# A change to a kernel

A Trainium2 kernel in Tile. Each change is traced through the code before it is run; then its result is given, and at the end why.

## The inputs

From the reference program:

~~~python
D_MODEL = 1024
BATCH = 1
SEQ = 1024
DEPTH = 2
CHUNK = 64
N_META = 16
N_MIXERS = 2
N_FOX = (DEPTH + 1) // 2
N_RWKV = DEPTH // 2
D_INNER = D_MODEL
FOX_HEAD_DIM = 64
FOX_HEADS = D_INNER // FOX_HEAD_DIM
Q_BLOCK = 128
FOX_IN = 4 * D_INNER + FOX_HEADS
RWKV_HEAD = 64
RWKV_HEADS = D_INNER // RWKV_HEAD
LORA_W = 64
LORA_A = 64
RWKV_IN = 4 * D_INNER + LORA_W + LORA_A
NORM_EPS = 1e-6
GN_EPS = 64e-5
DECAY_SCALE = math.exp(-0.5)
kernel_name = 'fox_rwkv7_meta_hybrid'
_drawn_inputs = setup_inputs
def setup_inputs(seed: int = 0) -> dict:
    key = jax.random.key(seed)
    ks = jax.random.split(key, 20)
    f32 = jnp.float32
    D = D_MODEL
    nrm = lambda kk, shape, s: jax.random.normal(kk, shape, f32) * s
    return {
        'x': nrm(ks[0], (BATCH, SEQ, D), 1.0),
        'meta_tokens': nrm(ks[1], (N_META, D), 1.0),
        'norm_pre': 1.0 + nrm(ks[2], (DEPTH, D), 0.02),
        'norm_post': 1.0 + nrm(ks[3], (DEPTH, D), 0.02),
        'fox_w_in': nrm(ks[4], (N_FOX, D, FOX_IN), D ** -0.5),
        'fox_b_f': jax.random.uniform(ks[5], (N_FOX, FOX_HEADS), f32, 1.0, 5.0),
        'fox_w_out': nrm(ks[6], (N_FOX, D_INNER, D), D_INNER ** -0.5),
        'rwkv_w_in': nrm(ks[7], (N_RWKV, D, RWKV_IN), D ** -0.5),
        'rwkv_mu': jax.random.uniform(ks[8], (N_RWKV, RWKV_IN), f32, 0.0, 1.0),
        'rwkv_w0': -0.5 + nrm(ks[9], (N_RWKV, D_INNER), 0.5),
        'rwkv_w_up': nrm(ks[10], (N_RWKV, LORA_W, D_INNER), 0.5 * LORA_W ** -0.5),
        'rwkv_a0': nrm(ks[11], (N_RWKV, D_INNER), 0.1),
        'rwkv_a_up': nrm(ks[12], (N_RWKV, LORA_A, D_INNER), 0.5 * LORA_A ** -0.5),
        'rwkv_k_k': 0.85 + nrm(ks[13], (N_RWKV, D_INNER), 0.05),
        'rwkv_k_a': 1.0 + nrm(ks[14], (N_RWKV, D_INNER), 0.05),
        'rwkv_r_k': nrm(ks[15], (N_RWKV, RWKV_HEADS, RWKV_HEAD), 0.1),
        'rwkv_ln_w': 1.0 + nrm(ks[16], (N_RWKV, D_INNER), 0.02),
        'rwkv_ln_b': nrm(ks[17], (N_RWKV, D_INNER), 0.02),
        'rwkv_w_out': nrm(ks[18], (N_RWKV, D_INNER, D), D_INNER ** -0.5),
    }
def setup_inputs(seed=0):
    import zlib
    import numpy as np
    out = dict(_drawn_inputs(seed))
    spreads = {}
    factors = {}
    for name, (base, spread) in spreads.items():
        noise = np.random.default_rng([zlib.crc32(name.encode()), seed]).standard_normal(out[name].shape)
        drawn = base * np.exp(spread * noise) if base else spread * noise
        out[name] = __import__('jax').numpy.asarray(drawn.astype(out[name].dtype))
    for name, factor in factors.items():
        out[name] = (out[name] * factor).astype(out[name].dtype)
    return out
~~~

## The kernel

This version passes the check below. Parts that the changes do not touch are left out, as marked.

~~~python
import math
from contextlib import ExitStack
import concourse.bass as bass
import concourse.tile as tile
from concourse import mybir
from concourse._compat import with_exitstack
from concourse.masks import make_identity
F32 = mybir.dt.float32
F32R = mybir.dt.float32r
AF = mybir.ActivationFunctionType
ALU = mybir.AluOpType
AX = mybir.AxisListType
PSUM = bass.MemoryType.PSUM
P = 128
D = 1024
KT = D // P
META = 16
SEQ = 1024
L = SEQ + META
NT = (L + P - 1) // P
LP = NT * P
NH = 16
HD = 64
NP = NH // 2
NORM_EPS = 1e-6
GN_EPS = 64e-5
DECAY = math.exp(-0.5)
NEG = -1.0e30
FCH = ((0, 384), (384, 384), (768, 272))
HV = ((0, 528, 48, ((0, 5), (5, 4))), (528, 512, 0, ((0, 4), (4, 4))))
MB = 5
MC = 9
LAG = 2
QCH = ((0, 256), (256, 256), (512, 256), (768, 272))
def drive(*streams):
    live = [[g, float(total), 0.0] for g, total in streams if g is not None]
    while live:
        live.sort(key=lambda s: s[2] / s[1])
        s = live[0]
        try:
            next(s[0])
            s[2] += 1
        except StopIteration:
            live.pop(0)
def seq(*gens):
    for g in gens:
        yield from g
def run(*gens):
    for _ in seq(*gens):
        pass
@with_exitstack
def fox_rwkv_kernel(
# ... lines 53 to 56 left out
    rwkv_k_a, rwkv_r_k, rwkv_ln_w, rwkv_ln_b, rwkv_w_out,
    out, dbg=None,
):
    nc = tc.nc
    pe, act, dve, pool, sp = nc.tensor, nc.scalar, nc.vector, nc.gpsimd, nc.sync
    dram = ctx.enter_context(tc.tile_pool(name="dram", bufs=1, space=bass.MemoryType.DRAM))
    h1_dram = dram.tile([L, D], F32, tag="h1", name="h1")
    zf_dram = dram.tile([NP, P, L], F32, tag="zf", name="zf")
    zr_dram = dram.tile([NP, P, SEQ], F32, tag="zr", name="zr")
    const = ctx.enter_context(tc.tile_pool(name="const", bufs=1, reuse_waits="tile"))
    ident = const.tile([P, P], F32, tag="ident", name="ident")
    make_identity(nc, ident)
    act.preload_act_table_set("natural_log_exp_and_others")
    eps_t = const.tile([P, 1], F32, tag="eps", name="eps")
    pool.memset(eps_t, NORM_EPS)
    ones = const.tile([P, P], F32, tag="ones", name="ones")
    pool.memset(ones, 1.0)
    zeros = const.tile([P, P], F32, tag="zeros", name="zeros")
    pool.memset(zeros, 0.0)
    wp = ctx.enter_context(tc.tile_pool(name="w", bufs=2, reuse_waits="tile"))
    def tok(i):
        return min(P, L - i * P)
    def rstd_of(pool_, ss, n, tag):
        r = pool_.tile([P, 1], F32, tag=tag, name=tag)
        act.activation(r[:n], ss[:n], AF.Ln, bias=eps_t[:n], scale=1.0 / D)
        act.activation(r[:n], r[:n], AF.Exp, scale=-0.5)
        return r
    def u_tile(tiles, banks, small, h, n, gB, parts):
        sq, un = tiles
        ss = small.tile([P, 1], F32, tag="ss", name="ss")
# ... lines 87 to 89 left out
        for half in range(2):
            pt = banks[half]()
            for j in range(4):
                k = half * 4 + j
                pe.transpose(pt[:, j, :n], un[:n, k * P : (k + 1) * P], ident[:n, :n])
            ks = slice(half * 4, half * 4 + 4)
            for a, b, dst in parts:
                hi, lo = dst(0, ks), dst(1, ks)
                act.activation(hi, pt[:, :, a:b], AF.Copy)
                dve.tensor_tensor(out=lo, in0=pt[:, :, a:b], in1=hi.bitcast(F32), op=ALU.subtract)
    def bcast_row(row_ap):
        return row_ap.partition_broadcast(P)
    def load_w(w_in, col, name):
        hi = wp.tile([P, KT, P], F32R, tag="whi", name="whi")
        lo = wp.tile([P, KT, P], F32R, tag="wlo", name="wlo")
        wv = w_in[0, :, col : col + P].rearrange("(k p) f -> p k f", p=P)
        for k0 in range(0, KT, 4):
            ks = slice(k0, k0 + 4)
            raw = wp.tile([P, 4, P], F32, tag="wraw", name="wraw")
            sp.dma_start(raw, wv[:, ks, :])
            act.activation(hi[:, ks, :], raw, AF.Copy)
            pool.tensor_tensor(out=lo[:, ks, :], in0=raw, in1=hi[:, ks, :].bitcast(F32), op=ALU.subtract)
        return hi, lo
    def proj_chunk(ps, w, u, cols, width):
        hi, lo = w
        n = 0
        for a, b in ((hi, u[0]), (hi, u[1]), (lo, u[0])):
            for k in range(KT):
                pe.matmul(ps[:, :width], a[:, k, :], b[:, k, cols : cols + width], start=n == 0, stop=n == 3 * KT - 1)
                n += 1
                if n % 6 == 0:
                    yield
    fx = ExitStack()
    fps = ctx.enter_context(ExitStack())
    pj = fps.enter_context(tc.tile_pool(name="fpj", bufs=2, space=PSUM, reuse_waits="tile"))
    pst = fps.enter_context(tc.tile_pool(name="fst", bufs=2, space=PSUM, reuse_waits="tile"))
    pmx = fps.enter_context(tc.tile_pool(name="fmx", bufs=1, space=PSUM, reuse_waits="tile"))
    pmisc = fps.enter_context(tc.tile_pool(name="fms", bufs=1, space=PSUM, reuse_waits="tile"))
    up = fx.enter_context(tc.tile_pool(name="u", bufs=1, reuse_waits="tile"))
    fset = fx.enter_context(tc.tile_pool(name="fset", bufs=1, reuse_waits="tile"))
    vp = fx.enter_context(tc.tile_pool(name="fv", bufs=3, reuse_waits="tile"))
    ep = fx.enter_context(tc.tile_pool(name="fe", bufs=LAG + 1, reuse_waits="tile"))
    sp2 = fx.enter_context(tc.tile_pool(name="fs", bufs=2, reuse_waits="tile"))
    uF = [up.tile([P, KT, L], F32R, tag=f"u{n}", name=f"u{n}") for n in ("hi", "lo")]
    NS = 4
    QX, QY, KX, KY = [None] * NS, [None] * NS, [None] * NS, [None] * NS
    def set_tile(nm, s, dt=F32R):
        return fset.tile([P, LP], dt, tag=f"{nm}{s}", name=f"{nm}{s}")
    rows2 = fset.tile([P, 1], F32, tag="rows2", name="rows2")
    pool.affine_select(out=rows2, in_=ones[:, 0:1], pattern=[[0, 1]], compare_op=ALU.is_ge, fill=0.0,
                       base=-66, channel_multiplier=1)
    cmask = fset.tile([P, P], F32, tag="cmask", name="cmask")
    pool.affine_select(out=cmask, in_=zeros, pattern=[[-1, P]], compare_op=ALU.is_ge, fill=NEG,
                       base=0, channel_multiplier=1)
    def head_set(s):
        QX[s], QY[s], KX[s], KY[s] = (set_tile(nm, s) for nm in ("qx", "qy", "kx", "ky"))
        act.activation(QX[s][64:68, :], ones[64:68, 0:1].to_broadcast([4, LP]), AF.Copy)
        dve.tensor_copy(KX[s][64:68, :], rows2[64:68, :].to_broadcast([4, LP]))
        dve.tensor_copy(QX[s][0:64, L:LP], zeros[0:64, : LP - L])
        dve.tensor_copy(KX[s][0:64, L:LP], zeros[0:64, : LP - L])
        dve.tensor_copy(KY[s][:, L:LP], zeros[:, : LP - L])
    gB = set_tile("ky", 3, F32)[:, :D]
    act.dma_start(gB, bcast_row(norm_pre[0]))
    for i in range(NT):
        n = tok(i)
        h = set_tile(("qx", "qy", "kx")[i % 3], 2, F32)[:, :D]
        if i == 0:
            sp.dma_start(h[:META], meta_tokens)
            sp.dma_start(h[META:P], x[0, 0 : P - META])
        else:
            sp.dma_start(h[:n], x[0, i * P - META : i * P - META + n])
        banks = (lambda: pst.tile([P, 4, P], F32, tag="st", name="tp"),
                 lambda: pmisc.tile([P, 4, P], F32, tag="pv", name="tp", bufs=2))
        tiles = (set_tile("ky", 2, F32)[:, :D], set_tile(("qx", "qy")[i % 2], 3, F32)[:, :D])
        u_tile(tiles, banks, sp2, h, n, gB, [(0, n, lambda q, ks, c=slice(i * P, i * P + n): uF[q][:, ks, c])])
    bf = fset.tile([NH, 1], F32, tag="bf", name="bf")
    act.dma_start(bf, fox_b_f[0].rearrange("(p o) -> p o", o=1))
    cb_dram = dram.tile([NH, 2, L], F32, tag="cb", name="cb")
    w = (wp.tile([P, KT, P], F32R, tag="whi", name="whi"), wp.tile([P, KT, P], F32R, tag="wlo", name="wlo"))
    wv = fox_w_in[0, :, 4 * D : 4 * D + NH].rearrange("(k p) f -> p k f", p=P)
    for k0 in range(0, KT, 4):
        ks = slice(k0, k0 + 4)
        raw = wp.tile([P, 4, P], F32, tag="wraw", name="wraw")
        pool.memset(raw, 0.0)
        sp.dma_start(raw[:, :, :NH], wv[:, ks, :])
        act.activation(w[0][:, ks, :], raw, AF.Copy)
        pool.tensor_tensor(out=w[1][:, ks, :], in0=raw, in1=w[0][:, ks, :].bitcast(F32), op=ALU.subtract)
    xb = vp.tile([P, NT, P], F32R, tag="vv", name="xb").rearrange("p a b -> p (a b)").bitcast(F32)[:NH, :L]
    for c0, cw in FCH:
        ps = pj.tile([P, 512], F32, tag="pj", name="pj")
        run(proj_chunk(ps, w, uF, c0, cw))
        dve.tensor_scalar(out=xb[:, c0 : c0 + cw], in0=ps[:NH, :cw], scalar1=bf, scalar2=None, op0=ALU.add)
    e = sp2.tile([P, L], F32, tag="zb", name="lf")[:NH, :]
    dve.scalar_tensor_tensor(out=e, in0=xb, scalar=-1.0, in1=xb, op0=ALU.mult, op1=ALU.min)
    act.activation(e, e, AF.Exp)
    act.activation(e, e, AF.Ln, bias=1.0)
    dve.tensor_scalar(out=xb, in0=xb, scalar1=0.0, scalar2=None, op0=ALU.min)
    dve.tensor_tensor(out=e, in0=e, in1=xb, op=ALU.subtract)
    one_r = sp2.tile([P, L], F32, tag="zb", name="one_r")[:NH, :]
    dve.memset(one_r, 1.0)
    dve.tensor_tensor_scan(out=xb, data0=one_r, data1=e, initial=0.0, op0=ALU.mult, op1=ALU.add)
    cbs = [vp.tile([P, NT, P], F32R, tag="vv", name="cb").rearrange("p a b -> p (a b)")[:NH, :L] for _ in range(2)]
    dve.tensor_copy(cbs[0], xb)
    dve.tensor_tensor(out=cbs[1], in0=xb, in1=cbs[0].bitcast(F32), op=ALU.subtract)
    for r in range(2):
        sp.dma_start(cb_dram[:, r, :], cbs[r].bitcast(F32))
    VV, ZB = {}, {}
    def proj_v(p):
        w = load_w(fox_w_in, 2 * D + p * P, "v")
        for hh in range(2):
            VV[2 * p + hh] = vp.tile([P, NT, P], F32R, tag="vv", name="vv")
        for c0, cw in FCH:
            ps = pj.tile([P, 512], F32, tag="pj", name="pj")
            yield from proj_chunk(ps, w, uF, c0, cw)
            vt = sp2.tile([P, 3 * P], F32, tag="vt", name="vt")
            if cw < 3 * P:
                pool.memset(vt[:, cw:], 0.0)
            act.activation(vt[:, :cw], ps[:, :cw], AF.Copy)
            pt = pj.tile([P, 4, P], F32, tag="pj", name="vtp")
            for j in range(3):
                pe.transpose(pt[:, j, :], vt[:, j * P : (j + 1) * P], ident)
            gs = slice(c0 // P, c0 // P + 3)
            for hh in range(2):
                vv = VV[2 * p + hh]
                src = pt[:, :3, hh * HD : (hh + 1) * HD]
                hi, lo = vv[:, gs, hh * HD : (hh + 1) * HD], vv[:, gs, HD - hh * HD : P - hh * HD]
                act.activation(hi, src, AF.Copy)
                dve.tensor_tensor(out=lo, in0=src, in1=hi.bitcast(F32), op=ALU.subtract)
    def proj_g(p):
        w = load_w(fox_w_in, 3 * D + p * P, "g")
        for c0, cw in FCH:
            ps = pj.tile([P, 512], F32, tag="pj", name="pj")
            yield from proj_chunk(ps, w, uF, c0, cw)
            s = sp2.tile([P, 3 * P], F32, tag="sg", name="sg")[:, :cw]
            act.activation(s, ps[:, :cw], AF.Exp, scale=-1.0)
            act.activation(s, s, AF.Ln, bias=1.0)
            act.activation(s, s, AF.Exp, scale=-1.0)
            dve.tensor_tensor(out=s, in0=ps[:, :cw], in1=s, op=ALU.mult)
            pool.tensor_tensor(out=s, in0=s, in1=ZB[p][:, c0 : c0 + cw], op=ALU.mult)
            sp.dma_start(zf_dram[p, :, c0 : c0 + cw], s)
    def proj_k(p):
        sets = [(2 * p + hh) % NS for hh in range(2)]
        w = load_w(fox_w_in, D + p * P, "k")
        for c0, cw in FCH:
            ps = pj.tile([P, 512], F32, tag="pj", name="pj")
            yield from proj_chunk(ps, w, uF, c0, cw)
            c = slice(c0, c0 + cw)
            for hh, s in enumerate(sets):
                src = ps[hh * HD : (hh + 1) * HD, :cw]
                act.activation(KX[s][0:64, c], src, AF.Copy)
                act.activation(KY[s][64:128, c], src, AF.Copy)
                dve.tensor_tensor(out=KY[s][0:64, c], in0=src, in1=KX[s][0:64, c].bitcast(F32), op=ALU.subtract)
        for hh, s in enumerate(sets):
            sp.dma_start(KX[s][64:66, :L].bitcast(F32), cb_dram[2 * p + hh])
    def proj_q(p):
        sets = [(2 * p + hh) % NS for hh in range(2)]
        w = load_w(fox_w_in, p * P, "q")
        for c0, cw in FCH:
            ps = pj.tile([P, 512], F32, tag="pj", name="pj")
            yield from proj_chunk(ps, w, uF, c0, cw)
            c = slice(c0, c0 + cw)
            for hh, s in enumerate(sets):
                src = ps[hh * HD : (hh + 1) * HD, :cw]
                act.activation(QX[s][0:64, c], src, AF.Copy, scale=0.125)
                act.activation(QY[s][0:64, c], src, AF.Copy, scale=0.125)
                dve.scalar_tensor_tensor(out=QY[s][64:128, c], in0=src, scalar=0.125,
                                         in1=QX[s][0:64, c].bitcast(F32), op0=ALU.mult, op1=ALU.subtract)
    def head_max(h):
        s = h % NS
        qx, kx = QX[s], KX[s]
        off = sp2.tile([P, 3, NT], F32, tag="off", name="off")
        mx = sp2.tile([P, NT], F32, tag="mx", name="mx")
        junk = sp2.tile([P, P], F32, tag="jk", name="jk")
        for qt in range(NT):
            wd = min(L, (qt + 1) * P)
            d0 = qt * P
            lhs = qx[0:66, d0 : d0 + P]
            for j, n0 in enumerate(range(0, wd, 512)):
                n1 = min(wd, n0 + 512)
                ps = pmx.tile([P, 512], F32, tag="mx", name="psmx")
                pe.matmul(ps[:, : n1 - n0], lhs, kx[0:66, n0:n1], start=True, stop=True)
                o1 = min(n1, d0) - n0
                if o1:
                    dve.tensor_reduce(out=off[:, j, qt : qt + 1], in_=ps[:, :o1], axis=AX.X, op=ALU.max)
                if n1 > d0:
                    dw = wd - d0
                    dve.tensor_tensor_reduce(out=junk[:, :dw], in0=ps[:, o1 : o1 + dw], in1=cmask[:, :dw], scale=1.0,
                                             scalar=off[:, j, qt : qt + 1] if o1 else -3.0e38,
                                             op0=ALU.add, op1=ALU.max, accum_out=mx[:, qt : qt + 1])
                yield
        dve.tensor_tensor(out=mx[:, 4:], in0=mx[:, 4:], in1=off[:, 0, 4:], op=ALU.max)
        dve.tensor_tensor(out=mx[:, 8:], in0=mx[:, 8:], in1=off[:, 1, 8:], op=ALU.max)
        pt = pmx.tile([P, 512], F32, tag="mx", name="pmt")
        pe.transpose(pt[:NT, :P], mx, ident)
        mr = sp2.tile([NT, 2, P], F32R, tag="mr", name="mr")
        act.activation(mr[:, 0, :], pt[:NT, :P], AF.Copy, scale=-1.0)
        dve.scalar_tensor_tensor(out=mr[:, 1, :], in0=pt[:NT, :P], scalar=-1.0, in1=mr[:, 0, :].bitcast(F32),
                                 op0=ALU.mult, op1=ALU.subtract)
        for r in range(2):
            sp.dma_start(qx[66 + r : 67 + r, :].bitcast(F32), mr[:, r, :].bitcast(F32))
    def head_main(h):
        s = h % NS
        p, hh = divmod(h, 2)
        qx, qy, kx, ky = QX[s], QY[s], KX[s], KY[s]
        if hh == 0:
            ZB[p] = sp2.tile([P, L], F32, tag="zb", name="zb")
        r0 = hh * HD
        rs = slice(r0, r0 + HD)
        os_ = slice(HD - r0, P - r0)
        def scores(c, kt):
            q0, qw = c["q0"], c["qw"]
            kn = min(P, L - kt * P)
            o = max(0, kt * P - q0)
            w = qw - o
            cs = slice(q0 + o, q0 + qw)
            ks = slice(kt * P, kt * P + P)
            ps = pst.tile([P, 512], F32, tag="st", name="st")
            pe.matmul(ps[:, :w], ky[:, ks], qy[:, cs], start=True, stop=False)
            pe.matmul(ps[:, :w], kx[0:68, ks], qx[0:68, cs], start=False, stop=True)
            if kt == 0:
                c["acc"] = sp2.tile([P, 272], F32, tag="acc", name="acc")
            acc = c["acc"]
            ex = ep.tile([P, 272], F32, tag="ex", name="ex") if kt else acc
            eh = ep.tile([P, 272], F32R, tag="eh", name="eh")
            el = ep.tile([P, 272], F32R, tag="el", name="el")
            act.activation(ex[:kn, :w], ps[:kn, :w], AF.Exp)
            if kt * P < q0:
                act.activation(eh[:kn, :w], ex[:kn, :w], AF.Copy)
            else:
                dw = min(P, w)
                pool.affine_select(out=ex[:kn, :dw], in_=ex[:kn, :dw], pattern=[[1, dw]],
                                   compare_op=ALU.is_ge, fill=0.0, base=0, channel_multiplier=-1)
                dve.tensor_copy(eh[:kn, :w], ex[:kn, :w])
            dve.tensor_tensor(out=el[:kn, :w], in0=ex[:kn, :w], in1=eh[:kn, :w].bitcast(F32), op=ALU.subtract)
            if kt:
                pool.tensor_tensor(out=acc[:kn, o:qw], in0=acc[:kn, o:qw], in1=ex[:kn, :w], op=ALU.add)
            return eh, el, kn, o, w
        def values(c, kt, eh, el, kn, o, w):
            q0, qw, nk = c["q0"], c["qw"], c["nk"]
            if kt == 0:
                c["po"] = pmisc.tile([P, 512], F32, tag="pv", name="pv", bufs=2)
            po = c["po"]
            for n, e in enumerate((eh, el)):
                pe.matmul(po[:, o:qw], VV[h][:kn, kt, :], e[:kn, :w],
                          start=kt == 0 and n == 0, stop=kt == nk - 1 and n == 1)
        def finish(c):
            q0, qw, po = c["q0"], c["qw"], c["po"]
            pl = pmisc.tile([P, 512], F32, tag="ms", name="ms")
            pe.matmul(pl[:, :qw], ones, c["acc"][:, :qw], start=True, stop=True)
            rl = sp2.tile([P, 272], F32, tag="rl", name="rl")
            act.activation(rl[rs, :qw], pl[rs, :qw], AF.Ln)
            act.activation(rl[rs, :qw], rl[rs, :qw], AF.Exp, scale=-1.0)
            ol = sp2.tile([P, 272], F32, tag="ol", name="ol")
            act.activation(ol[rs, :qw], po[os_, :qw], AF.Copy)
            dve.tensor_tensor(out=ol[rs, :qw], in0=po[rs, :qw], in1=ol[rs, :qw], op=ALU.add)
            dve.tensor_tensor(out=ZB[p][rs, q0 : q0 + qw], in0=ol[rs, :qw], in1=rl[rs, :qw], op=ALU.mult)
        late = []
        for q0, qw in QCH:
            c = dict(q0=q0, qw=qw, nk=min(NT, (q0 + qw + P - 1) // P))
            for kt in range(c["nk"]):
                r = scores(c, kt)
                late.append(lambda c=c, kt=kt, r=r: values(c, kt, *r))
                if kt == c["nk"] - 1:
                    late[-1] = lambda c=c, kt=kt, r=r: (values(c, kt, *r), finish(c))
                if len(late) > LAG:
                    late.pop(0)()
                yield
        for f in late:
            f()
# ... lines 359 to 361 left out
    MAIN, MAX, PROJ = 21, 14, 12
    drive((head_max(0), MAX), (proj_v(0), PROJ))
    head_set(2)
    head_set(3)
    for p in range(NP):
        last = p == NP - 1
        a = (seq(proj_k(p + 1), proj_q(p + 1)), 2 * PROJ) if not last else (proj_g(p - 1), PROJ)
        drive((head_main(2 * p), MAIN), (head_max(2 * p + 1), MAX), a)
        if last:
            drive((head_main(2 * p + 1), MAIN), (proj_g(p), PROJ))
        else:
            b = (seq(proj_v(p + 1), proj_g(p - 1)), 2 * PROJ) if p else (proj_v(p + 1), PROJ)
            drive((head_main(2 * p + 1), MAIN), (head_max(2 * p + 2), MAX), b)
    fx.close()
    upool = ctx.enter_context(tc.tile_pool(name="ur", bufs=1, side="right", reuse_waits="tile"))
    UW = HV[0][1] + 2
    uR = [upool.tile([P, KT, UW], F32R, tag=f"r{n}", name=f"r{n}") for n in ("hi", "lo")]
    T1 = HV[1][0] - 1
    u2_dram = dram.tile([2, P, KT, L - T1], F32, tag="u2", name="u2")
    for t in uR:
        dve.tensor_copy(t[:, :, 0:1], zeros[:, :KT].rearrange("p (k o) -> p k o", o=1))
    def load_wo(wo, raw_of, src):
        whi = wo.tile([P, KT, D], F32R, tag="whi", name="wohi")
        wlo = wo.tile([P, KT, D], F32R, tag="wlo", name="wolo")
        for k in range(KT):
            raw = raw_of()
            sp.dma_start(raw, src[k * P : (k + 1) * P, :])
            act.activation(whi[:, k, :], raw, AF.Copy)
            dve.tensor_tensor(out=wlo[:, k, :], in0=raw, in1=whi[:, k, :].bitcast(F32), op=ALU.subtract)
        return whi, wlo
    def out_proj(halves, zhi, zlo, whi, wlo):
        for half, ps in enumerate(halves):
            cs = slice(half * 512, half * 512 + 512)
            m = 0
            for a, b in ((zhi, whi), (zhi, wlo), (zlo, whi)):
                for k in range(KT):
                    pe.matmul(ps, a[:, k, :], b[:, k, cs], start=m == 0, stop=m == 3 * KT - 1)
                    m += 1
    def post_norm(small, halves, jk, h, n, gpost):
        ss = small.tile([P, 2], F32, tag="ss2", name="ss2")
        for half, ps in enumerate(halves):
            act.activation(jk[:n, :512], ps[:n], AF.Square, accum_out=ss[:n, half : half + 1])
        dve.tensor_tensor(out=ss[:n, 0:1], in0=ss[:n, 0:1], in1=ss[:n, 1:2], op=ALU.add)
        r = rstd_of(small, ss[:, 0:1], n, "rstd2")
        for half, ps in enumerate(halves):
            cs = slice(half * 512, half * 512 + 512)
            dve.scalar_tensor_tensor(out=jk[:n, cs], in0=ps[:n], scalar=r[:n], in1=gpost[:n, cs], op0=ALU.mult, op1=ALU.mult)
        pool.tensor_tensor(out=h[:n], in0=h[:n], in1=jk[:n], op=ALU.add)
    with ExitStack() as fo:
        wo = fo.enter_context(tc.tile_pool(name="wo", bufs=1, reuse_waits="tile"))
        t2 = fo.enter_context(tc.tile_pool(name="t2", bufs=2, reuse_waits="tile"))
        whi, wlo = load_wo(wo, lambda: t2.tile([P, D], F32, tag="wor", name="wor"), fox_w_out[0])
        gpost = wo.tile([P, D], F32, tag="gpost", name="gpost")
        act.dma_start(gpost, bcast_row(norm_post[0]))
        gpre = wo.tile([P, D], F32, tag="gpre", name="gpre")
        act.dma_start(gpre, bcast_row(norm_pre[1]))
        for i in range(NT):
            n = tok(i)
            z = t2.tile([P, KT, P], F32, tag="z2", name="z2")
            if n < P:
                pool.memset(z, 0.0)
            sp.dma_start(z[:, :, :n], zf_dram[:, :, i * P : i * P + n].rearrange("k p t -> p k t"))
            h = t2.tile([P, D], F32, tag="h2", name="h2")
            if i == 0:
                sp.dma_start(h[:META], meta_tokens)
                sp.dma_start(h[META:P], x[0, 0 : P - META])
            else:
                sp.dma_start(h[:n], x[0, i * P - META : i * P - META + n])
            zhi = t2.tile([P, KT, P], F32R, tag="zhi", name="zhi")
            zlo = t2.tile([P, KT, P], F32R, tag="zlo", name="zlo")
            act.activation(zhi, z, AF.Copy)
            dve.tensor_tensor(out=zlo, in0=z, in1=zhi.bitcast(F32), op=ALU.subtract)
            if i % 2:
                halves = [pmisc.tile([P, 512], F32, tag="pv", name="pm", bufs=2) for _ in range(2)]
            else:
                halves = [pj.tile([P, 512], F32, tag="pj", name="pm") for _ in range(2)]
            out_proj(halves, zhi, zlo, whi, wlo)
            jk = t2.tile([P, D], F32, tag="junk", name="junk")
            post_norm(t2, halves, jk, h, n, gpost)
            sp.dma_start(h1_dram[i * P : i * P + n, :], h[:n])
            t0, t1 = i * P, i * P + n
            parts = []
            if t0 <= HV[0][1]:
                e = min(t1, HV[0][1] + 1)
                parts.append((0, e - t0, lambda q, ks, c=slice(t0 + 1, e + 1): uR[q][:, ks, c]))
            if t1 > T1:
                f = max(t0, T1)
                us = [t2.tile([P, KT, P], F32R, tag=f"us{q}", name=f"us{q}") for q in range(2)]
                parts.append((f - t0, n, lambda q, ks, us=us, w=t1 - f: us[q][:, ks, :w]))
            banks = [lambda: pst.tile([P, 4, P], F32, tag="st", name="tp")] * 2
            u_tile((jk, t2.tile([P, D], F32, tag="un", name="un")), banks, t2, h, n, gpre, parts)
            if t1 > T1:
                for q in range(2):
                    sp.dma_start(u2_dram[q, :, :, f - T1 : t1 - T1], us[q][:, :, : t1 - f].bitcast(F32))
    fps.close()
    drp = ctx.enter_context(tc.tile_pool(name="drp", bufs=2, space=bass.MemoryType.DRAM))
    with ExitStack() as rx:
        rc = rx.enter_context(tc.tile_pool(name="rc", bufs=1, reuse_waits="tile"))
        r1 = rx.enter_context(tc.tile_pool(name="r1", bufs=1, reuse_waits="tile"))
        r2 = rx.enter_context(tc.tile_pool(name="r2", bufs=2, reuse_waits="tile"))
        rb = rx.enter_context(tc.tile_pool(name="rb", bufs=6, reuse_waits="tile"))
        rr = rx.enter_context(tc.tile_pool(name="rr", bufs=3, reuse_waits="tile"))
        pj = rx.enter_context(tc.tile_pool(name="rpj", bufs=2, space=PSUM, reuse_waits="tile"))
        psc = rx.enter_context(tc.tile_pool(name="rsc", bufs=1, space=PSUM, reuse_waits="tile"))
        pch = rx.enter_context(tc.tile_pool(name="rch", bufs=1, space=PSUM, reuse_waits="tile"))
        A, B = slice(0, 64), slice(64, 128)
        hsl = (A, B)
        vrow = r1.tile([P, 256], F32, tag="pr", name="vrow")[:, :P]
        off = {}
        n = 0
        for nm, t, cnt in (("mu", rwkv_mu, 33), ("w0", rwkv_w0, 8), ("a0", rwkv_a0, 8), ("kk", rwkv_k_k, 8),
                           ("ka", rwkv_k_a, 8), ("rk", rwkv_r_k, 8), ("lw", rwkv_ln_w, 8), ("lb", rwkv_ln_b, 8)):
            src = t[0] if nm != "rk" else t[0].rearrange("h d -> (h d)")
            act.dma_start(vrow[n : n + cnt, :], src.rearrange("(t p) -> t p", p=P))
            off[nm] = n
            n += cnt
        pv = psc.tile([P, 512], F32, tag="sc0", name="sc0")
        pe.transpose(pv[:, :n], vrow[:n, :], ident[:n, :n])
        vec = rc.tile([P, n], F32, tag="vec", name="vec")
        dve.tensor_copy(vec, pv[:, :n])
        omu = rc.tile([P, 33], F32, tag="omu", name="omu")
        dve.tensor_scalar(out=vec[:, 24:32], in0=vec[:, 24:32], scalar1=0.5, scalar2=None, op0=ALU.mult)
        dve.tensor_scalar(out=omu, in0=vec[:, 0:33], scalar1=-1.0, scalar2=1.0, op0=ALU.mult, op1=ALU.add)
        dve.tensor_scalar(out=omu[:, 24:32], in0=vec[:, 24:32], scalar1=-1.0, scalar2=0.5, op0=ALU.mult, op1=ALU.add)
        for nm in ("w0", "a0", "ka"):
            o = off[nm]
            dve.tensor_scalar(out=vec[:, o : o + 8], in0=vec[:, o : o + 8], scalar1=0.5, scalar2=None, op0=ALU.mult)
        oka = rc.tile([P, 8], F32, tag="oka", name="oka")
        dve.tensor_scalar(out=oka, in0=vec[:, off["ka"] : off["ka"] + 8], scalar1=-1.0, scalar2=1.0, op0=ALU.mult, op1=ALU.add)
        def col(nm, p):
            return vec[:, off[nm] + p : off[nm] + p + 1]
        m_le = rc.tile([P, HD], F32, tag="mle", name="mle")
        m_lt = rc.tile([P, HD], F32, tag="mlt", name="mlt")
        bsum = rc.tile([P, P], F32, tag="bsum", name="bsum")
        cent = rc.tile([P, P], F32, tag="cent", name="cent")
        pool.memset(bsum, 0.0)
        for hs in hsl:
            pool.memset(bsum[hs, hs], 1.0)
            for m, bs in ((m_le, 0), (m_lt, -1)):
                pool.affine_select(out=m[hs], in_=ones[hs, :HD], pattern=[[1, HD]], compare_op=ALU.is_ge, fill=0.0,
                                   base=bs, channel_multiplier=-1)
        dve.scalar_tensor_tensor(out=cent, in0=bsum, scalar=-1.0 / HD, in1=ident, op0=ALU.mult, op1=ALU.add)
        bs2 = rc.tile([P, 2], F32, tag="bs2", name="bs2")
        dve.tensor_copy(bs2[:, 0:1], bsum[:, 0:1])
        dve.tensor_copy(bs2[:, 1:2], bsum[:, HD : HD + 1])
        nhalf = rc.tile([P, 8], F32, tag="nhalf", name="nhalf")
        pool.memset(nhalf, -0.5)
        rst = rc.tile([P, MB, HD], F32, tag="rst", name="rst")
        pool.memset(rst, 1.0)
        pool.memset(rst[:, :, 0:1], 0.0)
        ML = MC * HD
        TW = rc.tile([P, ML], F32R, tag="TW", name="TW")
        TA = rc.tile([P, ML], F32R, tag="TA", name="TA")
        rS = rc.tile([P, 2, ML], F32, tag="rS", name="rS")
        vSs = [rc.tile([P, 2, ML], F32, tag=f"vS{n}", name=f"vS{n}") for n in range(2)]
        Es = [rc.tile([P, 2, ML], F32, tag=f"E{n}", name=f"E{n}") for n in range(2)]
        G = rc.tile([P, 2, ML], F32, tag="G", name="G")
        LTs = [rc.tile([P, 4 * MC, HD], F32, tag=f"LT{n}", name=f"LT{n}") for n in range(2)]
        for t in LTs:
            pool.memset(t[32:64, :, 0:32], 0.0)
        Sst = rc.tile([P, NP, HD], F32, tag="Sst", name="Sst")
        pool.memset(Sst, 0.0)
        def span(v, b):
            t0, n, pad, blocks = HV[v]
            c0, m = blocks[b]
            lo = pad if b == 0 else 0
            return c0 * HD, m * HD, lo, c0 * HD + lo - pad
        def mix(v, b, ps, j, dst):
            _, bw, lo, _ = span(v, b)
            nt = bw - lo
            tmp = r2.tile([P, MB * HD], F32, tag="mt", name="mt")
            act.activation(tmp[:, :nt], ps[:, 0:nt], AF.Identity, scale=vec[:, j : j + 1])
            dve.scalar_tensor_tensor(out=dst, in0=ps[:, 1 : nt + 1], scalar=omu[:, j : j + 1], in1=tmp[:, :nt],
                                     op0=ALU.mult, op1=ALU.add)
        def r_proj(v, b, w):
            _, bw, lo, u0 = span(v, b)
            ps = pj.tile([P, 512], F32, tag="pj", name="pj")
            run(proj_chunk(ps, w, uR, u0, bw - lo + 2))
            return ps
        def r_lora(v):
# ... lines 542 to 545 left out
            for b in range(2):
# ... lines 547 to 549 left out
                lw = r2.tile([P, MB * HD], F32, tag="ks", name="ks")
                mix(v, b, ps, 32, lw[:, :nt])
                th = r2.tile([P, MB * HD], F32, tag="tw", name="tw")
# ... lines 553 to 558 left out
        def r_stage1(s):
# ... lines 560 to 562 left out
            s["gam"] = r2.tile([P, 2, MC], F32, tag="gam", name="gam")
            s["ssd"] = drp.tile([4, MC * HD], F32, tag="ssd", name="ssd")
            pad = HV[v][2]
            for i in range(2):
# ... lines 567 to 576 left out
                for nm, t in (("wu", rwkv_w_up), ("au", rwkv_a_up)):
                    raw = r1.tile([P, P], F32, tag="luraw", name="luraw")
                    for hs in hsl:
                        sp.dma_start(raw[hs, :], t[0, :, p * P : (p + 1) * P])
                    hi = r1.tile([P, P], F32R, tag=nm + "h", name=nm + "h")
                    lo_ = r1.tile([P, P], F32R, tag=nm + "l", name=nm + "l")
# ... lines 583 to 591 left out
        def r_kblock(s, i, p, b, ps, lws):
# ... lines 593 to 597 left out
            F = lambda t: t.rearrange("p c t -> p (c t)")[:, :bw]
            kS = r2.tile([P, MB, HD], F32, tag="ks", name="ks")
# ... lines 600 to 603 left out
            for nm, (hi, lo_), T, half in (("tw", lws[0], TW, A), ("ta", lws[1], TA, B)):
                ps = psc.tile([P, 512], F32, tag="sc0" if half is A else "sc1", name="sc0")
                pe.matmul(ps[:, :bw], hi, T[:, cs], start=True, stop=False)
                pe.matmul(ps[:, :bw], lo_[half], T[half, cs], start=False, stop=True)
                t = r2.tile([P, MB, HD], F32, tag=nm, name=nm)
# ... lines 609 to 612 left out
            gi = r1.tile([P, MB, HD], F32, tag="gi", name="gi")
            dve.tensor_tensor_scan(out=F(gi), data0=F(rst), data1=F(thw), initial=0.0, op0=ALU.mult, op1=ALU.add)
            g65 = r1.tile([P, MB, HD + 1], F32, tag="g65", name="g65")
# ... lines 616 to 619 left out
            kk = r1.tile([P, MB, HD], F32, tag="kk", name="kk")
            dve.tensor_scalar(out=F(kk), in0=F(kS), scalar1=col("kk", p), scalar2=None, op0=ALU.mult)
            act.activation(F(thw), F(kk), AF.Square)
            ps = psc.tile([P, 512], F32, tag="sc0", name="sc0")
            pe.matmul(ps[:2, :bw], bs2, F(thw), start=True, stop=True)
            ssr = r1.tile([2, MB * HD], F32, tag="ssr", name="ssr")
            act.activation(ssr[:, :bw], ps[:2, :bw], AF.Copy)
            act.dma_start(s["ssd"][2 * i : 2 * i + 2, cs], ssr[:, :bw])
            AR = rb.tile([P, MB, 3, HD], F32, tag="AR", name="AR")
            PQ = rb.tile([P, MB, 2, HD], F32, tag="PQ", name="PQ")
            BK = rb.tile([P, MB, 2, HD], F32, tag="BK", name="BK")
# ... lines 631 to 636 left out
            kf = r1.tile([P, MB, HD], F32, tag="kf", name="kf")
# ... lines 638 to 644 left out
            ps = psc.tile([P, 512], F32, tag="sc1", name="sc1")
            pe.matmul(ps[:, :bw], bsum, rS[:, i, cs], start=True, stop=True)
            E = s["E"][:, i, cs]
            dve.tensor_tensor(out=E, in0=ps[:, :bw], in1=s["vS"][:, i, cs], op=ALU.mult)
            pool.tensor_scalar(out=E, in0=E, scalar1=col("lb", p), scalar2=None, op0=ALU.add)
            for j0 in range(0, nck, 4):
                m = min(4, nck - j0)
                js = slice(j0, j0 + m)
                pss = [psc.tile([P, 4, 2, HD], F32, tag=f"sc{hh}", name=f"sc{hh}") for hh in range(2)]
# ... lines 654 to 664 left out
        def r_invert(s):
            nu = 4 * s["nck"]
            NU = 2 * nu
            LT = s["LT"]
            ltd = drp.tile([64, 4 * MC, HD], F32, tag="ltd", name="ltd")
            act.dma_start(ltd[:, :nu, :], LT[64:128, :nu, :])
            lu = r1.tile([P, 4 * MC, 32], F32, tag="lu", name="lu")[:NU, :32, :]
            g = r1.tile([P, 32], F32, tag="g", name="g")[:NU]
# ... lines 673 to 682 left out
            tu = r1.tile([P, 32, 32], F32, tag="tu", name="tu")[:NU]
            pr = r1.tile([P, 256], F32, tag="pr", name="pr")[:NU]
# ... lines 685 to 694 left out
            ttd = drp.tile([8 * MC, 32, 32], F32, tag="ttd", name="ttd")
# ... lines 696 to 700 left out
            tg = r1.tile([P, 4 * MC, 32], F32, tag="lu", name="tg")
# ... lines 702 to 704 left out
            for u0 in range(0, nu, 16):
                m = min(16, nu - u0)
                ps = pch.tile([P, 16, 32], F32, tag=f"ch{n % 2}", name=f"mg{n % 2}")
# ... lines 708 to 711 left out
            for u0 in range(0, nu, 16):
                m = min(16, nu - u0)
                ps = pch.tile([P, 16, 32], F32, tag=f"ch{n % 2}", name=f"mg{n % 2}")
# ... lines 715 to 718 left out
        def r_stage2(s):
            v, q = s["v"], s["q"]
            for i in range(2):
                p = 2 * q + i
                w = load_w(rwkv_w_in, 3 * D + p * P, "g")
                for b in range(2):
# ... lines 725 to 728 left out
                    th = r2.tile([P, MB * HD], F32, tag="mt", name="mt")
# ... lines 730 to 732 left out
        def r_prep(s, i, c):
            m = min(2, s["nck"] - c)
            t = rr.tile([P, 2, 4, HD], F32, tag="rhs", name="rhs")
            w3 = rr.tile([P, 2, 2, HD], F32, tag="w3", name="w3")
            pv = pch.tile([P, 8, HD], F32, tag="vt", name="vt")
# ... lines 738 to 747 left out
        def r_scan(s):
# ... lines 749 to 757 left out
            for c in range(nck):
                e = c % 2
                lastc = c == nck - 1
                if not (v == 0 and c == 0) and y0 is None:
                    y0 = c
                    Y = pch.tile([P, 2, 4, HD], F32, tag="Y", name="Y")
                for i in range(2):
# ... lines 765 to 767 left out
                    S = (t[A, 3, :], t[B, 2, :])
                    ps = pch.tile([P, 8, HD], F32, tag=f"ch{i}", name=f"ch{i}")
                    zs = r1.tile([64, 2, HD], F32, tag=f"zs{i}", name=f"zs{i}")
# ... lines 771 to 778 left out
                    if not (lastc and v == 1):
                        sg = r1.tile([P, HD], F32, tag=f"Sg{i}", name=f"Sg{i}")
# ... lines 781 to 801 left out
        def r_fin(s, c0, Y):
            y = r2.tile([P, 2, 4, HD], F32, tag="y", name="y")
            act.activation(y, Y, AF.Copy)
            var = r2.tile([P, 8], F32, tag="va", name="va")
            yv = y.rearrange("p i c d -> p (i c) d")
            z = [r1.tile([P, 4, HD], F32, tag=f"z{i}", name=f"z{i}") for i in range(2)]
# ... lines 808 to 816 left out
            for i in range(2):
                p = 2 * s["q"] + i
                pt = pch.tile([P, 4, 2, HD], F32, tag="vt", name="vt")
# ... lines 820 to 846 left out
    with ExitStack() as ro:
        wo = ro.enter_context(tc.tile_pool(name="rwo", bufs=1, reuse_waits="tile"))
        wr = ro.enter_context(tc.tile_pool(name="rwr", bufs=2, reuse_waits="tile"))
        t2 = ro.enter_context(tc.tile_pool(name="rt2", bufs=2, reuse_waits="tile"))
        pm = ro.enter_context(tc.tile_pool(name="rpm", bufs=2, space=PSUM, reuse_waits="tile"))
        act.preload_act_table_set("natural_log_exp_and_others")
        whi = wo.tile([P, KT, D], F32R, tag="whi", name="wohi")
        wlo = wo.tile([P, KT, D], F32R, tag="wlo", name="wolo")
        for k in range(KT):
            raw = wr.tile([P, D], F32, tag="wor", name="wor")
# ... lines 857 to 859 left out
        gpost = wo.tile([P, D], F32, tag="gpost", name="gpost")
        act.dma_start(gpost, bcast_row(norm_post[1]))
        for i in range(SEQ // P):
            z = t2.tile([P, KT, P], F32, tag="z2", name="z2")
            sp.dma_start(z, zr_dram[:, :, i * P : (i + 1) * P].rearrange("k p t -> p k t"))
            h = t2.tile([P, D], F32, tag="h2", name="h2")
            sp.dma_start(h, h1_dram[META + i * P : META + (i + 1) * P, :])
            zhi = t2.tile([P, KT, P], F32R, tag="zhi", name="zhi")
            zlo = t2.tile([P, KT, P], F32R, tag="zlo", name="zlo")
            act.activation(zhi, z, AF.Copy)
            dve.tensor_tensor(out=zlo, in0=z, in1=zhi.bitcast(F32), op=ALU.subtract)
            ps = pm.tile([P, D], F32, tag="pm", name="pm")
# ... lines 872 to 878 left out
            jk = t2.tile([P, D], F32, tag="junk", name="junk")
            ss = t2.tile([P, 1], F32, tag="ss", name="ss")
# ... lines 881 to 885 left out
_INS = ['x', 'meta_tokens', 'norm_pre', 'norm_post', 'fox_w_in', 'fox_b_f', 'fox_w_out', 'rwkv_w_in', 'rwkv_mu',
        'rwkv_w0', 'rwkv_w_up', 'rwkv_a0', 'rwkv_a_up', 'rwkv_k_k', 'rwkv_k_a', 'rwkv_r_k', 'rwkv_ln_w',
        'rwkv_ln_b', 'rwkv_w_out']
_OUTS = [((1, 1024, 1024), 'float32')]
def kernel(**inputs):
# ... lines 891 to 897 left out
    for name in _INS:
        a = _np.ascontiguousarray(inputs[name])
        arrays[f"in_{name}_dram"] = a
        args.append(nc.dram_tensor(f"in_{name}_dram", a.shape, _mybir.dt.from_np(a.dtype), kind="ExternalInput").ap())
    for i, (shape, dtype) in enumerate(_OUTS):
        dt = _mybir.dt.from_np(_np.dtype(dtype))
        args.append(nc.dram_tensor(f"out_{i}_dram", shape, dt, kind="ExternalOutput").ap())
# ... lines 905 to 910 left out
~~~

## The check

Each version is built for the chip and then run in the instruction-level simulator with its race detector on. The run must end, and the outputs must be finite and agree with the reference within bounds. A version can fail by a data race, a semaphore race, a deadlock, NaN or inf, wrong values, a read of memory that it has not written, or a refusal by the build. The simulator fills memory that was never written with NaN and refuses most reads of bytes that still belong to an earlier tile. Tile gives a tile its slot at its first write; tiles of one tag take their slots in the order in which the code first writes them, while other ready work may be reordered; a deadlock over slots is found when the kernel is built.

## Change 1, to the kernel above

~~~diff
--- before.py
+++ after.py
@@ -117,7 +117,7 @@
             for k in range(KT):
                 pe.matmul(ps[:, :width], a[:, k, :], b[:, k, cols : cols + width], start=n == 0, stop=n == 3 * KT - 1)
                 n += 1
-                if n % 6 == 0:
+                if n % 3 == 0:
                     yield
     fx = ExitStack()
     fps = ctx.enter_context(ExitStack())
@@ -198,35 +198,48 @@
         w = load_w(fox_w_in, 2 * D + p * P, "v")
         for hh in range(2):
             VV[2 * p + hh] = vp.tile([P, NT, P], F32R, tag="vv", name="vv")
+        pend = []
         for c0, cw in FCH:
             ps = pj.tile([P, 512], F32, tag="pj", name="pj")
-            yield from proj_chunk(ps, w, uF, c0, cw)
+            for n, _ in enumerate(proj_chunk(ps, w, uF, c0, cw)):
+                if n == 6 // 3 and pend:
+                    pend.pop(0)()
+                yield
             vt = sp2.tile([P, 3 * P], F32, tag="vt", name="vt")
             if cw < 3 * P:
                 pool.memset(vt[:, cw:], 0.0)
             act.activation(vt[:, :cw], ps[:, :cw], AF.Copy)
-            pt = pj.tile([P, 4, P], F32, tag="pj", name="vtp")
-            for j in range(3):
-                pe.transpose(pt[:, j, :], vt[:, j * P : (j + 1) * P], ident)
-            gs = slice(c0 // P, c0 // P + 3)
-            for hh in range(2):
-                vv = VV[2 * p + hh]
-                src = pt[:, :3, hh * HD : (hh + 1) * HD]
-                hi, lo = vv[:, gs, hh * HD : (hh + 1) * HD], vv[:, gs, HD - hh * HD : P - hh * HD]
-                act.activation(hi, src, AF.Copy)
-                dve.tensor_tensor(out=lo, in0=src, in1=hi.bitcast(F32), op=ALU.subtract)
-    def proj_g(p):
+            def turn(vt=vt, c0=c0):
+                pt = pj.tile([P, 4, P], F32, tag="pj", name="vtp")
+                for j in range(3):
+                    pe.transpose(pt[:, j, :], vt[:, j * P : (j + 1) * P], ident)
+                gs = slice(c0 // P, c0 // P + 3)
+                for hh in range(2):
+                    vv = VV[2 * p + hh]
+                    src = pt[:, :3, hh * HD : (hh + 1) * HD]
+                    hi, lo = vv[:, gs, hh * HD : (hh + 1) * HD], vv[:, gs, HD - hh * HD : P - hh * HD]
+                    act.activation(hi, src, AF.Copy)
+                    dve.tensor_tensor(out=lo, in0=src, in1=hi.bitcast(F32), op=ALU.subtract)
+            pend.append(turn)
+        yield
+        pend.pop(0)()
+    def proj_g(p, late=None):
         w = load_w(fox_w_in, 3 * D + p * P, "g")
         for c0, cw in FCH:
             ps = pj.tile([P, 512], F32, tag="pj", name="pj")
             yield from proj_chunk(ps, w, uF, c0, cw)
-            s = sp2.tile([P, 3 * P], F32, tag="sg", name="sg")[:, :cw]
+            s = sp2.tile([P, 3 * P], F32, tag="sg", name="sg", bufs=3)[:, :cw]
             act.activation(s, ps[:, :cw], AF.Exp, scale=-1.0)
             act.activation(s, s, AF.Ln, bias=1.0)
             act.activation(s, s, AF.Exp, scale=-1.0)
             dve.tensor_tensor(out=s, in0=ps[:, :cw], in1=s, op=ALU.mult)
-            pool.tensor_tensor(out=s, in0=s, in1=ZB[p][:, c0 : c0 + cw], op=ALU.mult)
-            sp.dma_start(zf_dram[p, :, c0 : c0 + cw], s)
+            def apply(s=s, c0=c0, cw=cw):
+                pool.tensor_tensor(out=s, in0=s, in1=ZB[p][:, c0 : c0 + cw], op=ALU.mult)
+                sp.dma_start(zf_dram[p, :, c0 : c0 + cw], s)
+            if late is None:
+                apply()
+            else:
+                late.append(apply)
     def proj_k(p):
         sets = [(2 * p + hh) % NS for hh in range(2)]
         w = load_w(fox_w_in, D + p * P, "k")
@@ -259,7 +272,7 @@
         qx, kx = QX[s], KX[s]
         off = sp2.tile([P, 3, NT], F32, tag="off", name="off")
         mx = sp2.tile([P, NT], F32, tag="mx", name="mx")
-        junk = sp2.tile([P, P], F32, tag="jk", name="jk")
+        junk = sp2.tile([P, P], F32, tag="jk", name="jk", bufs=1)
         for qt in range(NT):
             wd = min(L, (qt + 1) * P)
             d0 = qt * P
@@ -279,9 +292,10 @@
                 yield
         dve.tensor_tensor(out=mx[:, 4:], in0=mx[:, 4:], in1=off[:, 0, 4:], op=ALU.max)
         dve.tensor_tensor(out=mx[:, 8:], in0=mx[:, 8:], in1=off[:, 1, 8:], op=ALU.max)
+        yield
         pt = pmx.tile([P, 512], F32, tag="mx", name="pmt")
         pe.transpose(pt[:NT, :P], mx, ident)
-        mr = sp2.tile([NT, 2, P], F32R, tag="mr", name="mr")
+        mr = sp2.tile([NT, 2, P], F32R, tag="mr", name="mr", bufs=1)
         act.activation(mr[:, 0, :], pt[:NT, :P], AF.Copy, scale=-1.0)
         dve.scalar_tensor_tensor(out=mr[:, 1, :], in0=pt[:NT, :P], scalar=-1.0, in1=mr[:, 0, :].bitcast(F32),
                                  op0=ALU.mult, op1=ALU.subtract)
@@ -336,30 +350,37 @@
             q0, qw, po = c["q0"], c["qw"], c["po"]
             pl = pmisc.tile([P, 512], F32, tag="ms", name="ms")
             pe.matmul(pl[:, :qw], ones, c["acc"][:, :qw], start=True, stop=True)
-            rl = sp2.tile([P, 272], F32, tag="rl", name="rl")
+            rl = sp2.tile([P, 272], F32, tag="rl", name="rl", bufs=1)
             act.activation(rl[rs, :qw], pl[rs, :qw], AF.Ln)
             act.activation(rl[rs, :qw], rl[rs, :qw], AF.Exp, scale=-1.0)
-            ol = sp2.tile([P, 272], F32, tag="ol", name="ol")
+            ol = sp2.tile([P, 272], F32, tag="ol", name="ol", bufs=1)
             act.activation(ol[rs, :qw], po[os_, :qw], AF.Copy)
             dve.tensor_tensor(out=ol[rs, :qw], in0=po[rs, :qw], in1=ol[rs, :qw], op=ALU.add)
             dve.tensor_tensor(out=ZB[p][rs, q0 : q0 + qw], in0=ol[rs, :qw], in1=rl[rs, :qw], op=ALU.mult)
-        late = []
+        late, ends, done = [], [], []
+        def advance():
+            if ends and len(done) >= ends[0][0]:
+                finish(ends.pop(0)[1])
+            if late:
+                late.pop(0)()
+            done.append(0)
         for q0, qw in QCH:
             c = dict(q0=q0, qw=qw, nk=min(NT, (q0 + qw + P - 1) // P))
             for kt in range(c["nk"]):
                 r = scores(c, kt)
                 late.append(lambda c=c, kt=kt, r=r: values(c, kt, *r))
                 if kt == c["nk"] - 1:
-                    late[-1] = lambda c=c, kt=kt, r=r: (values(c, kt, *r), finish(c))
+                    ends.append((len(done) + len(late) + 1, c))
                 if len(late) > LAG:
-                    late.pop(0)()
+                    advance()
                 yield
-        for f in late:
-            f()
+        while late or ends:
+            advance()
+            yield
     head_set(0)
     head_set(1)
     run(proj_k(0), proj_q(0))
-    MAIN, MAX, PROJ = 21, 14, 12
+    MAIN, MAX, PROJ = 21 + LAG, 15, 72 // 3
     drive((head_max(0), MAX), (proj_v(0), PROJ))
     head_set(2)
     head_set(3)
@@ -368,7 +389,10 @@
         a = (seq(proj_k(p + 1), proj_q(p + 1)), 2 * PROJ) if not last else (proj_g(p - 1), PROJ)
         drive((head_main(2 * p), MAIN), (head_max(2 * p + 1), MAX), a)
         if last:
-            drive((head_main(2 * p + 1), MAIN), (proj_g(p), PROJ))
+            late = []
+            drive((head_main(2 * p + 1), MAIN), (proj_g(p, late), PROJ))
+            for f in late:
+                f()
         else:
             b = (seq(proj_v(p + 1), proj_g(p - 1)), 2 * PROJ) if p else (proj_v(p + 1), PROJ)
             drive((head_main(2 * p + 1), MAIN), (head_max(2 * p + 2), MAX), b)
~~~

### Trace

1. The diff, in order.
   - `proj_chunk`: yields every 3 matmuls, not 6; 24 matmuls give 8 yields.
   - `proj_v`: the transpose and split move into `turn`, kept in `pend`; PSUM tag `pj` (2 slots), SBUF tags `vt`, `vv`.
   - `proj_g`: tag `sg` goes to `bufs=3`; the product with `ZB[p]` and the store to `zf_dram` move into `apply`, deferrable through `late`.
   - `head_max`: `jk` and `mr` go to one slot; one extra `yield` before the transpose.
   - `head_main`: `rl` and `ol` go to one slot; `finish` is delayed through `ends`/`done`/`advance`; the drain yields.
   - Weights `MAIN, MAX, PROJ`; the last drive passes `late` and flushes it afterwards.

2. `proj_chunk`. `start=n == 0` and `stop=n == 3 * KT - 1` are tested before `n += 1`, so the flags stay on matmuls 0 and 23. Only the interleaving points change. `r_proj` consumes it with `run`, so granularity does not matter there. The totals given to `drive` only divide the sort key; streams end on `StopIteration`, so an inexact weight loses no work.

3. `proj_v`, `pend` by hand. Chunk 0: `pend` is empty at `n == 6 // 3` (index 2 of 0..7); `turn0` is appended. Chunk 1: index 2 pops `turn0`; `turn1` is appended. Chunk 2 pops `turn1` and appends `turn2`. After the loop, `pend.pop(0)()` runs `turn2`. Every turn runs once. `vt` and `c0` are bound as defaults, so late binding does no harm; `p` and `VV` do not change under the call.

4. Does the `pj` tag run out of slots? First writes come in the order ps0, ps1, pt0, ps2, pt1, pt2. ps0 takes slot 0 and ps1 slot 1. pt0 needs slot 0, released by `act.activation(vt[:, :cw], ps[:, :cw], AF.Copy)`, issued after chunk 0 and before chunk 1. ps2 takes whichever slot is free: pt0's, whose readers are in `turn0`, or ps1's, released by the `vt` copy after chunk 1; both are already issued. pt1 needs the other of these two, whose readers are already issued too. pt2 comes after ps2's copy. Each wait points to earlier code, so no cycle arises. Only one projection stream runs in any `drive`, so no other stream takes `pj` in between.

5. Does a transpose in the middle of ps1's accumulation damage it? The Trainium skill's PSUM page says that `first_mm` clears bits over the 2 KiB bank of its output only. pt0 is [128, 4, 128] fp32, 2048 bytes per partition, in slot 0; ps1 occupies the other bank. ps1's bits stay set.

6. `vt` and `vv`. vt2 needs vt0's slot; the readers of vt0 are the transposes in `turn0`, issued in chunk 1, before vt2's memset. In the last chunk cw is 272, so columns 272..383 are zeroed before the transposes read them. `vv` has 3 slots: while `head_main(2p+1)` reads its tile, two new ones take the slots of heads 2p-1 and 2p, both finished in earlier drives. `proj_v` is exhausted before the next head reads `VV[h]`, `turn2` included.

7. `proj_g`. With `late is None`, `apply` runs at once, the old order. In the last drive three `s` tiles stay live until the flush; `sg` has 3 slots and the tiles of `proj_g(p - 1)` already have their stores issued in the preceding drive. So the third first write waits for nothing that is issued later. `apply` binds `s`, `c0` and `cw`. The flush follows the drive, hence follows all of `head_main(15)`'s finishes, and precedes `fx.close()`. The operands are both SBUF, legal for GpSimd.

8. `head_main`, counted. Scores step j is followed by advance j-2 from j=3. Item counts per chunk are 2, 4, 6 and 9. At step 2 done=0 and late=2, so `ends` gets 3; `finish(c0)` runs at the start of advance 4, in step 6. At step 6 done=3 and late=3, giving 7; `finish(c1)` runs at advance 8, step 10. At step 12: 9+3+1=13, advance 14, step 16. At step 21: 18+3+1=22, advance 23. The values concerned were issued at advances 2, 6, 12 and 21, each before its finish. In the drain, advances 20 to 23 run and `done` grows each time, so the loop ends after `finish(c3)`.

9. Does the delay starve `pv` (2 slots)? The po tiles are first written at advances 1, 3, 7 and 13. The third needs c0's slot: `finish(c0)` was issued in advance 4. The fourth needs c1's: advance 8. It closes.

10. Does it starve `acc` (2 slots)? acc tiles are first written at steps 1, 3, 7 and 13. The third needs acc c0, read by `pe.matmul(pl[:, :qw], ones, c["acc"][:, :qw], ...)` in step 6, before step 7. The fourth needs c1, finished in step 10. The margin is one step, but it holds. The pool additions into `acc` for every kt precede the finish, since scores of the chunk's last kt precede its values. `eh` and `el` still have 3 slots: step j needs item j-3, run in step j-1.

11. Single slots. `rl` and `ol` for the next finish wait for the previous finish's last DVE reads, which are earlier code. `ms` already had one slot. `jk` is written by reductions only, and one `head_max` runs per drive. `mr` waits for the previous head's two stores into `qx[66:68]`, issued in an earlier drive. No reader needs a second live copy.

12. The `yield` in `head_max`. `mx` is complete before it; `pmt` uses `pmx`, which no other stream touches. The rows 66 and 67 of set h%4 are stored before that drive ends, and `head_main(h)` starts in a later one. The concurrent `proj_k`/`proj_q(p + 1)` write sets 2p+2 and 2p+3 modulo 4, not those of 2p and 2p+1.

13. `ZB` lifetime: two `zb` slots. ZB[p+1]'s first write comes in `head_main(2p+2)`, after the drive that held `proj_g(p - 1)`; the slot of ZB[p-1] is free by then. Both row halves of ZB[p] are written before `proj_g(p)` applies.

14. Space: `sg` adds 1536 bytes per partition; `jk` returns 512, `mr` 1024, `rl` and `ol` 1088 each. The net is a fall of 2176. PSUM stays 2+2+1+2+1 = 8 banks.

15. Forecast: no fault appears in the printed lines. The riskiest new access is the later read of `acc` and `po` in `finish`, closed by the step 6 against step 7 count and by advances 4 and 8 preceding advances 7 and 13. A pass is expected.

Verdict before the run: it passes the check (chance of passing: 91 in 100).

### Result

The version passed the check.

## Why change 1 passed

A near version read memory that it had not written, or went out of bounds:

~~~text
RuntimeError: Attempt to read data for sbuf tensor zb_8831 (id: 1325) accessed memory that's potentially conflicting with
  - zb_6525 (line 304, id: 975)
~~~

From that version to this one (the hunks that bear on the fault; 4 others are left out):

~~~diff
--- before.py
+++ after.py
@@ -224,16 +224,21 @@
         yield
         pend.pop(0)()
-    def proj_g(p):
+    def proj_g(p, late=None):
         w = load_w(fox_w_in, 3 * D + p * P, "g")
         for c0, cw in FCH:
             ps = pj.tile([P, 512], F32, tag="pj", name="pj")
             yield from proj_chunk(ps, w, uF, c0, cw)
-            s = sp2.tile([P, 3 * P], F32, tag="sg", name="sg")[:, :cw]
+            s = sp2.tile([P, 3 * P], F32, tag="sg", name="sg", bufs=3)[:, :cw]
             act.activation(s, ps[:, :cw], AF.Exp, scale=-1.0)
             act.activation(s, s, AF.Ln, bias=1.0)
             act.activation(s, s, AF.Exp, scale=-1.0)
             dve.tensor_tensor(out=s, in0=ps[:, :cw], in1=s, op=ALU.mult)
-            pool.tensor_tensor(out=s, in0=s, in1=ZB[p][:, c0 : c0 + cw], op=ALU.mult)
-            sp.dma_start(zf_dram[p, :, c0 : c0 + cw], s)
+            def apply(s=s, c0=c0, cw=cw):
+                pool.tensor_tensor(out=s, in0=s, in1=ZB[p][:, c0 : c0 + cw], op=ALU.mult)
+                sp.dma_start(zf_dram[p, :, c0 : c0 + cw], s)
+            if late is None:
+                apply()
+            else:
+                late.append(apply)
     def proj_k(p):
         sets = [(2 * p + hh) % NS for hh in range(2)]
@@ -385,5 +390,8 @@
         drive((head_main(2 * p), MAIN), (head_max(2 * p + 1), MAX), a)
         if last:
-            drive((head_main(2 * p + 1), MAIN), (proj_g(p), PROJ))
+            late = []
+            drive((head_main(2 * p + 1), MAIN), (proj_g(p, late), PROJ))
+            for f in late:
+                f()
         else:
             b = (seq(proj_v(p + 1), proj_g(p - 1)), 2 * PROJ) if p else (proj_v(p + 1), PROJ)
~~~

The easiest break is the read of `ZB[p]` in the last pair, where `proj_g` runs beside the `head_main` still filling rows 64 to 127. Here `late.append(apply)` holds each product back, and `for f in late:` runs them after the drive, when every `finish` has been issued.

The near version multiplied inside `proj_g`. Its weights are not among the printed hunks; with those of change 1, after 8 projection calls the key is 8/24. `head_main` with weight 23 has then made 8 calls (8/23), so the projection goes next and reads columns 0 to 383. `finish(c1)`, which writes 256 to 511, comes only in step 10. Chunk 2 was early as well: `finish(c3)` needs call 25, but the projection's 25th call comes at key 1, after 23.

The unwritten columns still lie in a slot of an earlier tile of tag `zb`. That matches the message: a read of `zb_8831` meets `zb_6525`. Likely these are `ZB[7]` and `ZB[5]`; the message does not name the chunk. The deciding rule is the check's refusal of bytes that belong to an earlier tile. Tile cannot order a read behind a write that the code issues later.

The original drive placed each finish before the matching read: the ties at 4/12 and 12/12 went to `head_main`, and `finish(c2)` had already come in its call 14, before the tie at 8/12. The third `sg` slot lets three products wait.

The trace in hindsight. The forecast was right. Step 7 decided it: the flush follows all finishes of `head_main(15)`, and three `sg` slots hold the deferred tiles. Step 13 joins it to both row halves of `ZB[p]`. Recounted: finishes at advances 4, 8, 14 and 23, and a net space change of 1536 − 3712 = −2176 bytes. The pass settles the slot doubts of steps 4, 9, 10 and 11, since a deadlock over slots is found when the kernel is built; a run on the chip is not run. The trace did not compute how early an inline product would have read, which the near version's message shows. None of these steps rested on left-out lines.

To carry over. When a writer's last step is delayed in one interleaved stream, recount by the drive weights which reads in the other stream are issued before it, and move those reads behind the drive with enough slots to hold what waits.
